# A change to a kernel

A Trainium2 kernel in Tile for eight cores. Each change is traced through the code before it is run; then its result is given, and at the end why.

## The inputs

From the reference program:

~~~python
D_MODEL = 1024
BATCH = 1
SEQ = 512
DEPTH = 1
HEAD_DIM = 64
SSD_HEADS = 16
SSD_D_INNER = SSD_HEADS * HEAD_DIM
SSD_GROUPS = 4
SSD_STATE = 128
SSD_CONV = 4
SSD_CHUNK = 128
CONV_CH = SSD_D_INNER + 2 * SSD_GROUPS * SSD_STATE
ATT_HEADS = 16
ATT_D = ATT_HEADS * HEAD_DIM
DILATED_PATTERNS = ((128, 1), (512, 4), (2048, 16))
MIX_WIDTH = SSD_D_INNER + ATT_D
IN_PROJ_WIDTH = SSD_D_INNER + CONV_CH + SSD_HEADS + 3 * ATT_D
D_FF = 4 * D_MODEL
N_MOD = 6
EPS = 1e-6
kernel_name = 'hybrid_ssd_dilated_attn_block'
_first_inputs = setup_float32
~~~

The reference program's inputs, by name, type and shape, before any split over the cores:

~~~text
x: bfloat16 [1, 512, 1024]
c: bfloat16 [1, 1024]
norm1_w: bfloat16 [1, 1024]
norm2_w: bfloat16 [1, 1024]
w_ada: bfloat16 [1, 1024, 6144]
b_ada: bfloat16 [1, 6144]
w_in: bfloat16 [1, 1024, 6160]
conv_w: bfloat16 [1, 4, 2048]
conv_b: bfloat16 [1, 2048]
dt_bias: bfloat16 [1, 16]
a_log: bfloat16 [1, 16]
d_skip: bfloat16 [1, 16]
ssd_norm_w: bfloat16 [1, 1024]
q_norm_w: bfloat16 [1, 64]
k_norm_w: bfloat16 [1, 64]
attn_norm_w: bfloat16 [1, 1024]
w_out: bfloat16 [1, 2048, 1024]
w_ff1: bfloat16 [1, 1024, 4096]
w_ff2: bfloat16 [1, 4096, 1024]
~~~

## The kernel

This version passes the check below.

~~~python
from concourse import mybir
import concourse.bass as bass
A = mybir.AluOpType
F = mybir.ActivationFunctionType
X = mybir.AxisListType.X
bf = mybir.dt.bfloat16
f32 = mybir.dt.float32
f16 = mybir.dt.float16
i32 = mybir.dt.int32
u16 = mybir.dt.uint16
RG = [list(range(8))]
EPS = 1e-6
NEG = -1.0e30
def input_shard_spec():
    eight = ("core_a", "core_b", "hbm")
    return {
        "ssd_norm_w": (None, eight),
        "attn_norm_w": (None, eight),
        "dt_bias": (None, eight),
        "a_log": (None, eight),
        "d_skip": (None, eight),
        "w_out": (None, None, "hbm"),
        "w_ff1": (None, None, eight),
        "w_ff2": (None, None, "hbm"),
    }
def kernel(tc, ins, outs):
    nc = tc.nc
    V, S, G, T = nc.vector, nc.scalar, nc.gpsimd, nc.tensor
    out = outs[0]
    from contextlib import ExitStack
    es = ExitStack()
    pool = es.enter_context(tc.sbuf_pool(name="sb", bufs=1))
    wk = es.enter_context(tc.sbuf_pool(name="wk", bufs=2))
    ps = es.enter_context(tc.psum_pool(name="ps", bufs=1))
    early = es.enter_context(ExitStack())
    early.enter_context(tc.manual_schedule(engines={mybir.EngineType.PE, mybir.EngineType.DVE, mybir.EngineType.Activation}))
    S.preload_act_table_set("natural_log_exp_and_others")
    def bank(tag, shape=(128, 512), dt=f32, name=None):
        nb = {"big": 3, "tok": 3, "sm": 2}[tag]
        return ps.tile(list(shape), dt, tag=tag, bufs=nb, name=name or tag)
    def after(inst, src):
        tc.add_manual_dep(
            inst.ins, src.ins.name,
            mybir.DependencyInfo(mybir.DependencyClass.Sync, mybir.DependencyReason.DATA),
            reason="hold the load",
        )
    D = nc.sync
    prm = pool.tile([10, 128], bf, name="prm")
    prc = pool.tile([8, 128], bf, name="prc")
    prn = pool.tile([31, 128], bf, name="prn")
    w_ada = ins["w_ada"][0]
    b_ada = ins["b_ada"][0]
    w_in = ins["w_in"][0]
    xin = pool.tile([128, 4, 1024], bf, name="xin", tag="r0")
    def load_x(tb):
        D.dma_start(out=xin[:, tb, :], in_=ins["x"][0, tb * 128 : tb * 128 + 128, :])
    D.dma_start(out=prc[:, :], in_=ins["c"][0].rearrange("(k p) -> k p", p=128))
    for tb in range(4):
        load_x(tb)
    D.dma_start(out=prm[0:8, :], in_=ins["norm1_w"][0].rearrange("(k p) -> k p", p=128))
    pid = D.partition_id()
    c128 = pid * 128
    grp = pid // 2
    wad = pool.tile([128, 8, 256], bf, name="wad", tag="r4")
    D.dma_start(out=wad[:], in_=w_ada[:, bass.ds(pid * 256, 256)].rearrange("(k p) n -> p k n", p=128))
    D.dma_start(out=prm[8:10, :], in_=b_ada[bass.ds(pid * 256, 256)].rearrange("(j n) -> j n", j=2))
    D.dma_start(out=prn[27:31, :], in_=b_ada[bass.ds(pid * 512 + 2048, 512)].rearrange("(j n) -> j n", j=4))
    wch = pool.tile([128, 3, 8, 128], bf, name="wch")
    def load_ch(j, off):
        return D.dma_start(out=wch[:, j, :, :], in_=w_in[:, bass.ds(off, 128)].rearrange("(k p) n -> p k n", p=128))
    wtok = pool.tile([128, 2, 8, 2, 128], bf, name="wtok")
    def load_tok(j, off):
        return D.dma_start(out=wtok[:, j // 2, :, j % 2, :], in_=w_in[:, bass.ds(c128 + off, 128)].rearrange("(k p) n -> p k n", p=128))
    load_tok(0, 3088)
    load_tok(1, 4112)
    cw = ins["conv_w"][0]
    cb_ = ins["conv_b"]
    D.dma_start(out=prn[0:4, :], in_=cw[:, bass.ds(c128, 128)])
    D.dma_start(out=prn[4:8, :], in_=cw[:, bass.ds(grp * 128 + 1024, 128)])
    D.dma_start(out=prn[8:12, :], in_=cw[:, bass.ds(grp * 128 + 1536, 128)])
    D.dma_start(out=prn[12:13, :], in_=cb_[:, bass.ds(c128, 128)])
    D.dma_start(out=prn[13:15, :], in_=cb_[0].rearrange("(s n) -> s n", s=4)[2:4, bass.ds(grp * 128, 128)])
    hpar = pool.tile([128, 3, 2], bf, name="hpar")
    pooled = []
    for o, n_ in ((17, "q_norm_w"), (18, "k_norm_w")):
        pooled.append(G.dma_start(out=prn[o : o + 1, :].rearrange("o (d n) -> o d n", d=2), in_=ins[n_][:, :].unsqueeze(1).to_broadcast([1, 2, 64])))
    pooled.append(G.dma_start(out=prn[15:16, :], in_=ins["ssd_norm_w"][:, :]))
    pooled.append(G.dma_start(out=prn[16:17, :], in_=ins["attn_norm_w"][:, :]))
    pooled.append(G.dma_start(out=prn[19:27, :], in_=ins["norm2_w"][0].rearrange("(k p) -> k p", p=128)))
    for o, n_ in enumerate(("dt_bias", "a_log", "d_skip")):
        pooled.append(G.dma_start(out=hpar[:, o, :], in_=ins[n_][:, :].partition_broadcast(128)))
    held = [load_ch(0, c128 + 1024), load_ch(1, grp * 128 + 2048), load_tok(2, 5136), load_ch(2, grp * 128 + 2560)]
    wdt = pool.tile([128, 8, 2], bf, name="wdt")
    held.append(D.dma_start(out=wdt[:], in_=w_in[:, bass.ds(pid * 2 + 3072, 2)].rearrange("(k p) n -> p k n", p=128)))
    held.append(load_tok(3, 0))
    wae = pool.tile([128, 8, 512], bf, name="wae", tag="r1")
    big = [held[-2], held[-1]]
    for q in range(2):
        big.append(D.dma_start(
            out=wae[:, q * 4 : q * 4 + 4, :],
            in_=w_ada[q * 512 : q * 512 + 512, bass.ds(pid * 512 + 2048, 512)].rearrange("(k p) n -> p k n", p=128),
        ))
    xown = pool.tile([128, 512], bf, name="xown")
    D.dma_start(out=xown[:], in_=ins["x"][0, bass.ds(grp * 128, 128), bass.ds((pid % 2) * 512, 512)])
    wo = [pool.tile([128, 8, 512], bf, name=f"wo{q}") for q in range(2)]
    wov = ins["w_out"][0].rearrange("(k p) n -> p k n", p=128)
    for q in (1, 0):
        for e in range(2):
            big.append(D.dma_start(out=wo[q][:, e * 4 : e * 4 + 4, :], in_=wov[:, q * 8 + e * 4 : q * 8 + e * 4 + 4, :]))
    w1 = pool.tile([128, 8, 512], bf, name="w1")
    w1v = ins["w_ff1"][0].rearrange("(k p) n -> p k n", p=128)
    for e in range(2):
        big.append(D.dma_start(out=w1[:, e * 4 : e * 4 + 4, :], in_=w1v[:, e * 4 : e * 4 + 4, :]))
    w2 = pool.tile([128, 8, 4, 512], bf, name="w2")
    w2v = ins["w_ff2"][0].rearrange("(r j p) n -> p r j n", p=128, j=4)
    for j in range(4):
        for e in range(2):
            big.append(D.dma_start(out=w2[:, e * 4 : e * 4 + 4, j, :], in_=w2v[:, e * 4 : e * 4 + 4, j, :]))
    for a_, b_ in zip(big, big[2:]):
        after(b_, a_)
    idf = pool.tile([128, 128], f32, name="idf")
    G.memset(idf[:], 1.0)
    G.affine_select(out=idf[:], in_=idf[:], pattern=[[-1, 128]], compare_op=A.is_equal, fill=0.0, base=0, channel_multiplier=1)
    idb = pool.tile([128, 128], bf, name="idb")
    V.tensor_copy(idb[:], idf[:])
    idh = pool.tile([128, 128], f16, name="idh")
    V.tensor_copy(idh[:], idf[:])
    eps = pool.tile([128, 1], f32, name="eps")
    V.memset(eps[:], EPS)
    tri = pool.tile([128, 128], f32, name="tri")
    G.memset(tri[:], 1.0)
    G.affine_select(out=tri[:], in_=tri[:], pattern=[[1, 128]], compare_op=A.is_ge, fill=0.0, base=0, channel_multiplier=-1)
    trineg = pool.tile([128, 128], bf, name="trineg")
    trib = pool.tile([128, 128], bf, name="trib")
    V.tensor_copy(trib[:], tri[:])
    V.tensor_scalar(trineg[:], tri[:], -NEG, NEG, op0=A.mult, op1=A.add)
    ssx = pool.tile([128, 4], f32, name="ssx")
    rsx = pool.tile([128, 4], f32, name="rsx")
    xh = pool.tile([128, 4, 1024], f16, name="xh", tag="r2")
    junk = pool.tile([128, 1024], bf, name="junk")
    junk2 = pool.tile([128, 1024], bf, name="junk2", tag="y")
    xT = [bank("tok" if i == 3 else "big", (128, 2, 512), f16, f"xT{i}") for i in range(4)]
    def warm(a_, b_, n_):
        pw = bank("tok", name="pw")
        for i in range(n_):
            T.matmul(pw[:, 0 : b_.shape[1]], a_, b_, start=True, stop=True)
    def x_square(tb):
        if tb != 1:
            S.activation(junk[:], xin[:, tb, :], F.Square, accum_out=ssx[:, tb : tb + 1])
        else:
            V.tensor_tensor_reduce(junk2[:], xin[:, tb, :], xin[:, tb, :], 1.0, 0.0, A.mult, A.add, ssx[:, tb : tb + 1])
    def x_stat(tb):
        S.activation(rsx[:, tb : tb + 1], ssx[:, tb : tb + 1], F.Ln, scale=1.0 / 1024.0, bias=eps[:])
        S.activation(rsx[:, tb : tb + 1], rsx[:, tb : tb + 1], F.Exp, scale=-0.5)
    def x_rest(tb):
        if tb != 2:
            x_stat(tb)
        if tb != 2:
            V.tensor_scalar(xh[:, tb, :], xin[:, tb, :], rsx[:, tb : tb + 1], None, op0=A.mult)
        for k in range(8):
            T.transpose(xT[k // 2][:, k % 2, tb * 128 : tb * 128 + 128], xh[:, tb, k * 128 : k * 128 + 128], idh[:])
    nstream = [0]
    def exchange(dst, src, **kw):
        nstream[0] += 1
        with tc.collective(replica_groups=RG, shared_outs=[dst], sems=1, stream=f"x{nstream[0]}") as cc:
            (recv,) = cc.sems
            inc = cc.remote_dma_broadcast_einops(dst, src, remote_sem=recv, **kw)
            cc.wait_inc(recv, inc, acquire=[dst])
    def allgather(dst, src):
        exchange(dst, src, repeat="R p f -> S p R f")
    def alltoall(dst, src):
        exchange(dst, src, rearrange="R p S f -> S p R f")
    pcp = bank("sm", (128, 64), bf, "pcp")
    T.transpose(pcp[:, 0:8], prc[:, :], idb[0:8, 0:8])
    pa_ = pool.tile([128, 18], f32, name="pa_")
    V.tensor_copy(pa_[:, 0:8], pcp[:, 0:8])
    ce = pool.tile([128, 8], f32, name="ce")
    S.activation(ce[:], pa_[:, 0:8], F.Exp, scale=-1.0)
    V.tensor_scalar(ce[:], ce[:], 1e30, 1.0, op0=A.min, op1=A.add)
    V.reciprocal(ce[:], ce[:])
    ca = pool.tile([128, 8], f16, name="ca")
    V.tensor_tensor(ca[:], ce[:], pa_[:, 0:8], op=A.mult)
    rel = pool.tile([128, 128], i32, name="rel")
    rel_i = G.iota(rel[:], pattern=[[-1, 128]], base=128, channel_multiplier=1)
    for d in pooled:
        after(d, rel_i)
    mi = pool.tile([128, 2, 128], i32, name="mi", tag="tm1")
    V.tensor_scalar(mi[:, 0, :], rel[:], 3, None, op0=A.bitwise_and)
    V.tensor_scalar(mi[:, 1, :], rel[:], 15, None, op0=A.bitwise_and)
    mf = pool.tile([128, 2, 128], f32, name="mf", tag="tm0")
    V.tensor_scalar(mf[:], mi[:], 0.0, None, op0=A.is_equal)
    warm(idb[:], idb[:], 28)
    x_square(0)
    x_square(1)
    x_rest(0)
    x_square(2)
    x_rest(1)
    x_stat(2)
    x_square(3)
    mp = bank("sm", (128, 2), f32, "mp")
    for j in range(2):
        for k in range(8):
            T.matmul(mp[:, j : j + 1], wad[:, k, j * 128 : j * 128 + 128], ca[:, k : k + 1], start=k == 0, stop=k == 7)
    V.tensor_scalar(xh[:, 2, :], xin[:, 2, :], rsx[:, 2:3], None, op0=A.mult)
    T.transpose(pcp[:, 32:42], prm[:, :], idb[0:10, 0:10])
    V.tensor_copy(pa_[:, 8:18], pcp[:, 32:42])
    mo = pool.tile([128, 2], f32, name="mo")
    mo_i = V.tensor_tensor(mo[:], mp[:], pa_[:, 16:18], op=A.add)
    x_rest(2)
    x_rest(3)
    warm(xh[:, 3, 0:128], xh[:, 3, 0:256], 11)
    for d in held:
        after(d, mo_i)
    ma = pool.tile([128, 8, 2], f32, name="ma")
    allgather(ma[:], mo[:])
    mav = ma[:].rearrange("p r j -> p (r j)")
    q0 = pool.tile([128, 512], f16, name="q0")
    q1 = pool.tile([128, 512], f16, name="q1")
    kT = pool.tile([128, 512], f16, name="kT")
    G.memset(q0[64:128, :], 0.0)
    G.memset(q1[0:64, :], 0.0)
    vaug = pool.tile([128, 4, 2, 65], bf, name="vaug")
    G.memset(vaug[:, :, :, 64:65], 1.0)
    u = pool.tile([128, 3, 515], bf, name="u", tag="r5")
    G.memset(u[:, :, 0:3], 0.0)
    pc = pool.tile([128, 31], f32, name="pc")
    diag = pool.tile([128, 12, 128], bf, name="diag", tag="r6")
    wqk = pool.tile([128, 1], f32, name="wqk")
    ncb = pool.tile([128, 3], f32, name="ncb")
    aneg = pool.tile([128, 2], f32, name="aneg")
    dtb = pool.tile([128, 2], f32, name="dtb")
    dsk = pool.tile([128, 2], f32, name="dsk")
    def par_diag(b):
        for i in range(b * 4, b * 4 + 4):
            V.tensor_scalar(diag[:, i, :], idb[:], pc[:, i : i + 1], None, op0=A.mult)
    def par():
        pcq = bank("sm", (128, 64), bf, "pcq")
        T.transpose(pcq[:, 0:31], prn[:, :], idb[0:31, 0:31])
        V.tensor_copy(pc[:], pcq[:, 0:31])
        V.scalar_tensor_tensor(wqk[:], pc[:, 17:18], -0.125, pc[:, 18:19], op0=A.mult, op1=A.mult)
        V.tensor_scalar(ncb[:], pc[:, 12:15], -1.0, None, op0=A.mult)
        S.activation(aneg[:], hpar[:, 1, :], F.Exp)
        V.tensor_scalar(aneg[:], aneg[:], -1.0, None, op0=A.mult)
        V.tensor_copy(dtb[:], hpar[:, 0, :])
        V.tensor_copy(dsk[:], hpar[:, 2, :])
    g1 = pool.tile([128, 8], f32, name="g1")
    V.scalar_tensor_tensor(g1[:], mav[:, 8:16], 1.0, pa_[:, 8:16], op0=A.add, op1=A.mult)
    h1 = pool.tile([128, 8, 512], f16, name="h1", tag="r3")
    for k in (0, 2, 6, 1, 3, 4, 7, 5):
        src = xT[k // 2][:, k % 2, :]
        if k in (2, 3, 7):
            S.activation(h1[:, k, :], src, F.Identity, bias=mav[:, k : k + 1], scale=g1[:, k : k + 1])
        else:
            V.tensor_scalar(h1[:, k, :], src, g1[:, k : k + 1], mav[:, k : k + 1], op0=A.mult, op1=A.add)
    act = pool.tile([128, 3, 512], bf, name="act")
    ses = {}
    def ch_proj(b):
        pu = bank("big", name="pu")
        for k in range(8):
            T.matmul(pu[:], wch[:, b, k, :], h1[:, k, :], start=k == 0, stop=k == 7)
        if b != 1:
            S.copy(u[:, b, 3:515], pu[:])
        else:
            V.tensor_copy(u[:, b, 3:515], pu[:])
    def ch_conv(b):
        pv = bank("big", name="pv")
        for i in range(4):
            T.matmul(pv[:], diag[:, b * 4 + i, :], u[:, b, i : i + 512], start=i == 0, stop=i == 3)
        se = wk.tile([128, 512], f32, name="se", tag="w2k", bufs=3)
        S.activation(se[:], pv[:], F.Exp, bias=ncb[:, b : b + 1], scale=-1.0)
        V.tensor_scalar(se[:], se[:], 1e18, None, op0=A.min)
        ses[b] = (pv, se)
    def ch_silu(b):
        pv, se = ses[b]
        S.activation(se[:], se[:], F.Ln, bias=1.0)
        S.activation(se[:], se[:], F.Exp, scale=-1.0)
        V.scalar_tensor_tensor(act[:, b, :], pv[:], pc[:, 12 + b : 13 + b], se[:], op0=A.add, op1=A.mult)
    relf = pool.tile([128, 128], f32, name="relf")
    V.tensor_copy(relf[:], rel[:])
    cnt = pool.tile([128, 3, 128], f32, name="cnt", tag="yo")
    V.tensor_tensor(cnt[:, 0, :], mf[:, 0, :], mf[:, 1, :], op=A.add)
    V.scalar_tensor_tensor(cnt[:, 1, :], relf[:], 128.0, cnt[:, 0, :], op0=A.is_le, op1=A.add)
    V.tensor_scalar(cnt[:, 2, :], cnt[:, 0, :], 1.0, None, op0=A.add)
    V.scalar_tensor_tensor(cnt[:, 2, :], relf[:], 128.0, cnt[:, 2, :], op0=A.is_ge, op1=A.mult)
    mask = pool.tile([128, 4, 128], f32, name="mask")
    lc = pool.tile([128, 3, 128], f32, name="lc", tag="hst")
    V.tensor_scalar(lc[:], cnt[:], 1.0, None, op0=A.max)
    S.activation(lc[:], lc[:], F.Ln)
    V.tensor_scalar(cnt[:], cnt[:], 0.0, -NEG, op0=A.is_equal, op1=A.mult)
    V.tensor_tensor(mask[:, 1:4, :], cnt[:], lc[:], op=A.subtract)
    V.tensor_copy(mask[:, 0, :], mask[:, 1, :])
    dts = pool.tile([128, 4, 2], f32, name="dts")
    dta = pool.tile([128, 4, 2], f32, name="dta")
    dtt = pool.tile([128, 4, 2], f32, name="dtt")
    dtp = pool.tile([128, 2, 4, 2], bf, name="dtp")
    nacs = pool.tile([128, 4, 2], f32, name="nacs")
    eacs = pool.tile([128, 4, 2], f32, name="eacs")
    last = pool.tile([128, 4, 2], f32, name="last")
    lm = pool.tile([128, 2, 512], f32, name="lm", tag="r4")
    dec = pool.tile([128, 4, 2], f32, name="dec")
    cdec = pool.tile([128, 4, 2], f32, name="cdec")
    def dt_proj():
        ptd = bank("sm", (128, 8), f32, "ptd")
        for tb in range(4):
            for k in range(8):
                T.matmul(ptd[:, tb * 2 : tb * 2 + 2], h1[:, k, tb * 128 : tb * 128 + 128], wdt[:, k, :], start=k == 0, stop=k == 7)
        V.tensor_tensor(dts[:], ptd[:].rearrange("p (t h) -> p t h", h=2), dtb[:].unsqueeze(1).to_broadcast([128, 4, 2]), op=A.add)
        V.tensor_scalar(dtt[:], dts[:], -1.0, None, op0=A.mult)
        V.tensor_tensor(dtt[:], dtt[:], dts[:], op=A.min)
        S.activation(dtt[:], dtt[:], F.Exp)
        S.activation(dtt[:], dtt[:], F.Ln, bias=1.0)
        V.scalar_tensor_tensor(dts[:], dts[:], 0.0, dtt[:], op0=A.max, op1=A.add)
        V.tensor_tensor(dta[:], dts[:], aneg[:].unsqueeze(1).to_broadcast([128, 4, 2]), op=A.mult)
        V.tensor_copy(dtp[:, 0], dta[:])
        V.tensor_tensor(dtp[:, 1], dta[:], dtp[:, 0], op=A.subtract)
    def decay():
        pac = bank("sm", (128, 8), f32, "pac")
        for e in range(2):
            T.matmul(pac[:], trib[:], dtp[:, e].rearrange("p t h -> p (t h)"), start=e == 0, stop=e == 1)
        prs = []
        for h in range(2):
            pr_ = bank("tok", (128, 4, 128), f32, "pr_")
            for c in range(4):
                for e in range(2):
                    T.matmul(pr_[:, c, :], dtp[:, e, c, h : h + 1].to_broadcast([128, 128]), trib[:], start=e == 0, stop=False)
                T.matmul(pr_[:, c, :], idb[:], trineg[:], start=False, stop=True)
            prs.append(pr_)
        V.tensor_scalar(nacs[:].rearrange("p t h -> p (t h)"), pac[:], -1.0, None, op0=A.mult)
        S.activation(eacs[:].rearrange("p t h -> p (t h)"), pac[:], F.Exp)
        for h in range(2):
            V.tensor_copy(last[:, :, h], prs[h][:, :, 127])
            for c in range(4):
                S.activation(lm[:, h, c * 128 : c * 128 + 128], prs[h][:, c, :], F.Exp, bias=nacs[:, c, h : h + 1])
        V.tensor_tensor(dec[:], last[:], nacs[:], op=A.add)
        S.activation(dec[:], dec[:], F.Exp)
        S.activation(cdec[:], last[:], F.Exp)
    zg = pool.tile([128, 4, 128], bf, name="zg")
    ze = pool.tile([128, 4, 128], f32, name="ze", tag="ze")
    zr = pool.tile([128, 4, 128], bf, name="zr")
    rq = pool.tile([128, 2, 8], f32, name="rq")
    qks = {}
    def tok_mm(pt, tb, w, k, first, last):
        T.matmul(pt[:, tb % 2, :], h1[:, k, tb * 128 : tb * 128 + 128], wtok[:, w, k].rearrange("p a b -> p (a b)"), start=first, stop=last)
    def qk_proj():
        pts = [bank("tok", (128, 2, 256), f32, "pt") for g in range(2)]
        ks = (0, 2, 6, 3, 1, 4, 7, 5)
        for e in range(2):
            for k in ks:
                for g in range(2):
                    tok_mm(pts[g], g * 2 + e, 0, k, k == ks[0], k == ks[-1])
        for g in range(2):
            ptv = pts[g][:].rearrange("p e n -> p (e n)")
            sq = wk.tile([128, 8, 64], f32, name="sq", tag="w2k", bufs=3)
            S.activation(sq[:].rearrange("p a b -> p (a b)"), ptv, F.Square, scale=0.125)
            V.tensor_reduce(rq[:, g, :], sq[:], axis=X, op=A.add)
            S.activation(rq[:, g, :], rq[:, g, :], F.Ln, bias=eps[:])
            S.activation(rq[:, g, :], rq[:, g, :], F.Exp, scale=-0.5)
            qk = wk.tile([128, 8, 64], f16, name="qk")
            V.tensor_tensor(
                qk[:], ptv.rearrange("p (a b) -> p a b", a=8),
                rq[:, g, :].unsqueeze(2).to_broadcast([128, 8, 64]), op=A.mult,
            )
            qks[g] = qk
    def qk_tr(g):
        sl = slice(g * 256, g * 256 + 256)
        qkf = qks[g][:].rearrange("p (e w a) b -> p e w (a b)", e=2, w=2)
        ptr = bank("sm", (128, 2, 256), f16, "ptr")
        for w in range(2):
            for e in range(2):
                T.transpose(ptr[:, w, e * 128 : e * 128 + 128], qkf[:, e, w, :], idh[:])
        V.tensor_scalar(kT[:, sl], ptr[:, 1, :], wqk[:], None, op0=A.mult)
        V.tensor_copy(q0[0:64, sl], ptr[0:64, 0, :])
        V.tensor_copy(q1[64:128, sl], ptr[64:128, 0, :])
    def vz_proj(g):
        pt = bank("tok", (128, 2, 256), f32, "pt")
        for tb in (2 * g, 2 * g + 1):
            for k in range(8):
                tok_mm(pt, tb, 1, k, k == 0, k == 7)
        V.tensor_copy(vaug[:, 2 * g : 2 * g + 2, :, 0:64], pt[:, :, 0:128].rearrange("p e (h d) -> p e h d", h=2))
        S.activation(ze[:, 2 * g : 2 * g + 2, :], pt[:, :, 128:256], F.Exp, scale=-1.0)
        S.copy(zr[:, 2 * g : 2 * g + 2, :], pt[:, :, 128:256])
    def z_silu():
        V.tensor_scalar(ze[:], ze[:], 1e18, None, op0=A.min)
        S.activation(ze[:], ze[:], F.Ln, bias=1.0)
        S.activation(ze[:], ze[:], F.Exp, scale=-1.0)
        G.tensor_tensor(zg[:], zr[:], ze[:], op=A.mult)
    ob = pool.tile([128, 4, 128], bf, name="ob")
    send_a = pool.tile([128, 8, 130], u16, name="send_a")
    ssa = pool.tile([128, 4], f32, name="ssa")
    nmx = pool.tile([128, 8], f32, name="nmx")
    rden = pool.tile([128, 4, 2], f32, name="rden")
    at = {}
    def att_a(i):
        qb, h = i // 2, i % 2
        W = (qb + 1) * 128
        sp = bank("tok", name="sp")
        T.matmul(sp[:, 0:W], (q0, q1)[h][:, qb * 128 : qb * 128 + 128], kT[:, 0:W], start=True, stop=True)
        sm = wk.tile([128, 512], f32, name="smk", tag="w2k", bufs=3)
        V.tensor_tensor_reduce(
            sm[:, 0:W], sp[:, 0:W], mask[:, 3 - qb :, :].rearrange("p a b -> p (a b)"),
            1.0, 3.0e38, A.add, A.min, nmx[:, i : i + 1],
        )
        pr = wk.tile([128, 512], bf, name="pr", bufs=3)
        S.activation(pr[:, 0:W], sm[:, 0:W], F.Exp, bias=nmx[:, i : i + 1], scale=-1.0)
        at[i] = pr
    def att_c(i):
        qb = i // 2
        pr = at[i]
        pT = bank("big", (128, 4, 128), bf, "pT")
        for kb in range(qb + 1):
            T.transpose(pT[:, kb, :], pr[:, kb * 128 : kb * 128 + 128], idb[:])
        pTs = wk.tile([128, 4, 128], bf, name="pTs", bufs=3)
        V.tensor_copy(pTs[:, 0 : qb + 1, :], pT[:, 0 : qb + 1, :])
        at[i] = pTs
    def att_d(i):
        qb, h = i // 2, i % 2
        if h == 0:
            at["po"] = bank("sm", (128, 2, 65), f32, "po")
        po = at["po"]
        for kb in range(qb + 1):
            T.matmul(po[:, h, :], at[i][:, kb, :], vaug[:, kb, h, :], start=kb == 0, stop=kb == qb)
        if h == 1:
            V.reciprocal(rden[:, qb, :], po[:, :, 64])
            V.tensor_tensor(
                ob[:, qb, :].rearrange("p (h d) -> p h d", h=2), po[:, :, 0:64],
                rden[:, qb, :].unsqueeze(2).to_broadcast([128, 2, 64]), op=A.mult,
            )
            S.activation(junk[:, 0:128], ob[:, qb, :], F.Square, accum_out=ssa[:, qb : qb + 1])
    def att_step(t):
        if t < 8:
            att_a(t)
        if 1 <= t < 9:
            att_c(t - 1)
        if 2 <= t:
            att_d(t - 2)
    def pack(send, tok, ss, wcol, name):
        for d in range(2):
            G.tensor_copy(send[:].rearrange("p (t d) f -> p t d f", d=2)[:, :, d, 128:130].bitcast(f32), ss[:].unsqueeze(2))
        yT = bank("big", (128, 4, 128), bf, name)
        for tb in range(4):
            T.transpose(yT[:, tb, :], tok[:, tb, :], idb[:])
        sv = send[:].rearrange("p (t d) f -> p t d f", d=2)
        V.tensor_scalar(sv[:, :, 0, 0:128].bitcast(bf), yT[:], wcol, None, op0=A.mult)
        S.activation(sv[:, :, 1, 0:128].bitcast(bf), yT[:], F.Copy, scale=wcol)
    recv_a = pool.tile([128, 8, 130], u16, name="recv_a")
    recv_s = pool.tile([128, 8, 130], u16, name="recv_s")
    xst = pool.tile([128, 4, 2, 64], bf, name="xst")
    xsb = pool.tile([128, 4, 2, 64], bf, name="xsb")
    xdt = pool.tile([128, 4, 2, 64], bf, name="xdt")
    xdd = pool.tile([128, 4, 2, 64], bf, name="xdd")
    Bt = pool.tile([128, 3, 128], bf, name="Bt")
    M = pool.tile([128, 2, 4, 128], bf, name="M", tag="M")
    hst = pool.tile([128, 3, 128], f32, name="hst", tag="hst")
    hsb = pool.tile([128, 3, 128], bf, name="hsb")
    y = pool.tile([128, 4, 2, 64], f32, name="y", tag="y")
    yo = pool.tile([128, 3, 2, 64], f32, name="yo", tag="yo")
    yb = pool.tile([128, 4, 128], bf, name="yb")
    sss = pool.tile([128, 4], f32, name="sss")
    send_s = pool.tile([128, 8, 130], u16, name="send_s")
    def ssd_x():
        pxs = bank("big", (128, 4, 128), bf, "pxs")
        for c in range(4):
            T.transpose(pxs[:, c, :], act[:, 0, c * 128 : c * 128 + 128], idb[:])
        V.tensor_copy(xsb[:], pxs[:].rearrange("p c (h d) -> p c h d", h=2))
        V.tensor_tensor(xdt[:], xsb[:], dts[:].unsqueeze(3).to_broadcast([128, 4, 2, 64]), op=A.mult)
        G.tensor_tensor(xdd[:, 0:3], xdt[:, 0:3], dec[:, 0:3].unsqueeze(3).to_broadcast([128, 3, 2, 64]), op=A.mult)
        for h in range(2):
            G.tensor_scalar(xst[:, :, h, :], xsb[:, :, h, :], dsk[:, h : h + 1], None, op0=A.mult)
    def ssd_b():
        pB = bank("big", (128, 3, 128), bf, "pB")
        for c in range(3):
            T.transpose(pB[:, c, :], act[:, 1, c * 128 : c * 128 + 128], idb[:])
        V.tensor_copy(Bt[:], pB[:])
    def ssd_m():
        pcb = bank("big", (128, 4, 128), f32, "pcb")
        for c in range(4):
            T.matmul(pcb[:, c, :], act[:, 1, c * 128 : c * 128 + 128], act[:, 2, c * 128 : c * 128 + 128], start=True, stop=True)
        for h in range(2):
            V.tensor_tensor(M[:, h], pcb[:], lm[:, h, :].rearrange("p (c l) -> p c l", c=4), op=A.mult)
    def ssd_h():
        pst = bank("big", (128, 3, 128), f32, "pst")
        for c in range(3):
            T.matmul(pst[:, c, :], Bt[:, c, :], xdd[:, c].rearrange("p h d -> p (h d)"), start=True, stop=True)
        V.tensor_copy(hst[:, 0, :], pst[:, 0, :])
        for c in (1, 2):
            for h in range(2):
                hs = slice(h * 64, h * 64 + 64)
                V.scalar_tensor_tensor(hst[:, c, hs], hst[:, c - 1, hs], cdec[:, c, h : h + 1], pst[:, c, hs], op0=A.mult, op1=A.add)
        G.tensor_copy(hsb[:], hst[:])
    pys = []
    def ssd_d():
        pyd = bank("big", (128, 4, 128), f32, "pyd")
        for c in range(4):
            T.matmul(pyd[:, c, :], idb[:], xst[:, c].rearrange("p h d -> p (h d)"), start=True, stop=False)
            for h in range(2):
                T.matmul(pyd[:, c, h * 64 : h * 64 + 64], M[:, h, c, :], xdt[:, c, h, :], start=False, stop=h == 1)
        pys.append(pyd)
    def ssd_o():
        pyo = bank("big", (128, 3, 128), f32, "pyo")
        for c in range(3):
            T.matmul(pyo[:, c, :], act[:, 2, (c + 1) * 128 : (c + 2) * 128], hsb[:, c, :], start=True, stop=True)
        V.tensor_tensor(yo[:], pyo[:].rearrange("p c (h d) -> p c h d", h=2), eacs[:, 1:4].unsqueeze(3).to_broadcast([128, 3, 2, 64]), op=A.mult)
        V.tensor_tensor(y[:, 1:4], pys[0][:, 1:4, :].rearrange("p c (h d) -> p c h d", h=2), yo[:], op=A.add)
    def ssd_y():
        V.tensor_tensor(yb[:, 0, :], pys[0][:, 0, :], zg[:, 0, :], op=A.mult)
        V.tensor_tensor(yb[:, 1:4, :], y[:, 1:4].rearrange("p c h d -> p c (h d)"), zg[:, 1:4, :], op=A.mult)
        for c in range(4):
            jk = junk[:, 128 * (c + 1) : 128 * (c + 2)]
            if c % 2:
                S.activation(jk, yb[:, c, :], F.Square, accum_out=sss[:, c : c + 1])
            else:
                V.tensor_tensor_reduce(jk, yb[:, c, :], yb[:, c, :], 1.0, 0.0, A.mult, A.add, sss[:, c : c + 1])
        pack(send_s, yb, sss, pc[:, 15:16], "yT")
        alltoall(recv_s[:], send_s[:])
    mb = pool.tile([128, 8, 4], f32, name="mb")
    mbv = mb[:].rearrange("p r j -> p (r j)")
    def mods():
        mp2 = bank("sm", (128, 4), f32, "mp2")
        for j in range(4):
            for k in range(8):
                T.matmul(mp2[:, j : j + 1], wae[:, k, j * 128 : j * 128 + 128], ca[:, k : k + 1], start=k == 0, stop=k == 7)
        mo2 = pool.tile([128, 4], f32, name="mo2")
        V.tensor_tensor(mo2[:], mp2[:], pc[:, 27:31], op=A.add)
        allgather(mb[:], mo2[:])
    qk_proj()
    par()
    early.close()
    for b in range(3):
        par_diag(b)
    qk_tr(0)
    ch_proj(0)
    qk_tr(1)
    att_step(0)
    dt_proj()
    ch_proj(1)
    ch_conv(0)
    att_step(1)
    decay()
    vz_proj(0)
    ch_silu(0)
    att_step(2)
    ch_proj(2)
    ssd_x()
    ch_conv(1)
    att_step(3)
    ch_silu(1)
    ch_conv(2)
    mods()
    att_step(4)
    vz_proj(1)
    ch_silu(2)
    ssd_b()
    att_step(5)
    ssd_m()
    ssd_h()
    att_step(6)
    z_silu()
    ssd_d()
    ssd_o()
    att_step(7)
    ssd_y()
    att_step(8)
    att_step(9)
    pack(send_a, ob, ssa, pc[:, 16:17], "oT")
    alltoall(recv_a[:], send_a[:])
    vpid = nc.vector.partition_id()
    half = vpid % 2
    g2a = pool.tile([128, 8], f32, name="g2a")
    V.scalar_tensor_tensor(g2a[:], mbv[:, 16:24], 1.0, pc[:, 19:27], op0=A.add, op1=A.mult)
    g2 = pool.tile([128, 4], f32, name="g2")
    V.tensor_copy(g2[:], g2a[:, bass.ds(half * 4, 4)])
    mh = pool.tile([128, 2, 4], f16, name="mh")
    V.tensor_copy(mh[:, 0, :], mbv[:, bass.ds(half * 4, 4)])
    V.tensor_copy(mh[:, 1, :], mbv[:, bass.ds(half * 4 + 24, 4)])
    sh2 = pool.tile([128, 8], f16, name="sh2")
    V.tensor_copy(sh2[:], mbv[:, 8:16])
    gbc = pool.tile([128, 2, 512], f32, name="gbc")
    for j in range(2):
        pg = bank("tok", (128, 4, 128), f32, "pg")
        for q in range(4):
            T.matmul(pg[:, q, :], mh[:, j, q : q + 1].to_broadcast([128, 128]), idh[:], start=True, stop=True)
        S.copy(gbc[:, j, :], pg[:].rearrange("p a b -> p (a b)"))
    late = es.enter_context(ExitStack())
    late.enter_context(tc.manual_schedule(engines={mybir.EngineType.PE, mybir.EngineType.DVE, mybir.EngineType.Activation}))
    def bcast(dst, vec, name):
        n_ = vec.shape[1]
        hl = pool.tile([128, 2, n_], bf, name=name)
        V.tensor_copy(hl[:, 0, :], vec)
        V.tensor_tensor(hl[:, 1, :], vec, hl[:, 0, :], op=A.subtract)
        for g in range(n_):
            for e in range(2):
                T.matmul(dst[:, g, :], hl[:, e, g : g + 1].to_broadcast([128, 128]), idb[:], start=e == 0, stop=e == 1)
    rs = pool.tile([128, 4], f32, name="rs")
    V.tensor_reduce(rs[:], recv_s[:, :, 128:130].bitcast(f32).rearrange("p (g d) o -> p g (d o)", d=2), axis=X, op=A.add)
    S.activation(rs[:], rs[:], F.Ln, scale=1.0 / 256.0, bias=eps[:])
    S.activation(rs[:], rs[:], F.Exp, scale=-0.5)
    warm(idb[:], mask[:, 1:3, :].rearrange("p a b -> p (a b)").bitcast(bf), 3)
    prb = bank("tok", (128, 4, 128), f32, "prb")
    bcast(prb, rs[:], "rsp")
    yn = pool.tile([128, 8, 128], bf, name="yn")
    pb = bank("big", name="pb")
    for g in range(4):
        V.tensor_tensor(yn[:, 2 * g : 2 * g + 2, :], recv_s[:, 2 * g : 2 * g + 2, 0:128].bitcast(bf), prb[:, g, :].unsqueeze(1).to_broadcast([128, 2, 128]), op=A.mult)
        for r in (2 * g, 2 * g + 1):
            T.matmul(pb[:], yn[:, r, :], wo[0][:, r, :], start=r == 0, stop=r == 7)
    ra = pool.tile([128, 1], f32, name="ra")
    V.tensor_reduce(ra[:], recv_a[:, :, 128:130].bitcast(f32).rearrange("p r o -> p (r o)"), axis=X, op=A.add)
    S.activation(ra[:], ra[:], F.Ln, scale=1.0 / 1024.0, bias=eps[:])
    S.activation(ra[:], ra[:], F.Exp, scale=-0.5)
    ga = pool.tile([128, 512], f32, name="ga", tag="M")
    V.tensor_scalar(ga[:], gbc[:, 0, :], ra[:], None, op0=A.mult)
    xn1 = pool.tile([128, 512], f32, name="xn1", tag="ze")
    V.tensor_tensor(xn1[:], pb[:], gbc[:, 0, :], op=A.mult)
    V.tensor_tensor(xn1[:], xn1[:], xown[:], op=A.add)
    pas = [bank("big", (128, 256), f32, f"pa{n}") for n in range(2)]
    for n in range(2):
        for r in range(8):
            T.matmul(pas[n][:], recv_a[:, r, 0:128].bitcast(bf), wo[1][:, r, n * 256 : n * 256 + 256], start=r == 0, stop=r == 7)
    xn = pool.tile([128, 512], f32, name="xn")
    xb = pool.tile([128, 512], bf, name="xb")
    xs2 = pool.tile([128, 2], f32, name="xs2")
    send_x = [pool.tile([128, 256 + 2 * n], u16, name=f"send_x{n}") for n in range(2)]
    recv_x = [pool.tile([128, 8, 256 + 2 * n], u16, name=f"recv_x{n}", tag=("r0", "r2")[n]) for n in range(2)]
    tms = [pool.tile([128, 256], f32, name=f"tm{n}", tag=f"tm{n}") for n in range(2)]
    for n in range(2):
        nsl = slice(n * 256, n * 256 + 256)
        V.tensor_tensor(tms[n][:], pas[n][:], ga[:, nsl], op=A.mult)
        V.tensor_tensor(xb[:, nsl], tms[n][:], xn1[:, nsl], op=A.add)
        px = bank("tok", (128, 2, 128), bf, "px")
        for q in range(2):
            T.transpose(px[:, q, :], xb[:, n * 256 + q * 128 : n * 256 + q * 128 + 128], idb[:])
        S.activation(junk[:, nsl], xb[:, nsl], F.Square, accum_out=xs2[:, n : n + 1])
        V.tensor_tensor(
            send_x[n][:, 0:256].bitcast(bf).rearrange("p (q t) -> p q t", q=2), px[:],
            g2[:, 2 * n : 2 * n + 2].unsqueeze(2).to_broadcast([128, 2, 128]), op=A.mult,
        )
        if n == 1:
            V.tensor_tensor(send_x[1][:, 256:258].bitcast(f32), xs2[:, 0:1], xs2[:, 1:2], op=A.add)
        allgather(recv_x[n][:], send_x[n][:])
    pbb = bank("tok", name="pbb")
    for k in range(8):
        T.matmul(pbb[:], sh2[:, k : k + 1].to_broadcast([128, 128]), w1[:, k, :], start=k == 0, stop=k == 7)
    bB = pool.tile([128, 512], f16, name="bB")
    S.copy(bB[:], pbb[:])
    for n in range(2):
        nsl = slice(n * 256, n * 256 + 256)
        G.tensor_tensor(xn[:, nsl], tms[n][:], xn1[:, nsl], op=A.add)
    xg = [recv_x[n][:, :, 0:256].bitcast(bf).rearrange("p (t d) (q c) -> p d q t c", d=2, q=2) for n in range(2)]
    recv_h = [pool.tile([128, 8, 128], bf, name=f"recv_h{j}", tag=f"r{3 + j}") for j in range(4)]
    send_h = [pool.tile([128, 4, 2, 128], bf, name=f"send_h{j}") for j in range(4)]
    def ff_bias(j):
        T.matmul(pfs[j][:], bB[:, j * 128 : j * 128 + 128], dgr[:].rearrange("p t c -> p (t c)"), start=False, stop=True)
    pfs = [bank("tok" if j == 3 else "big", name="pf") for j in range(4)]
    for n in range(2):
        if n == 1:
            r2 = pool.tile([128, 4], f32, name="rr2")
            V.tensor_reduce(r2[:], recv_x[1][:, :, 256:258].bitcast(f32).rearrange("p (t d) o -> p t (d o)", d=2), axis=X, op=A.add)
            S.activation(r2[:], r2[:], F.Ln, scale=1.0 / 1024.0, bias=eps[:])
            ri = pool.tile([128, 4], f32, name="ri")
            S.activation(ri[:], r2[:], F.Exp, scale=0.5)
            rsq = pool.tile([128, 4], f32, name="rsq")
            S.activation(rsq[:], r2[:], F.Exp, scale=-1.0)
            dgr = pool.tile([128, 4, 128], f16, name="dgr")
            for t in range(4):
                V.tensor_scalar(dgr[:, t, :], idh[:], ri[:, t : t + 1], None, op0=A.mult)
            rown = pool.tile([128, 1], f32, name="rown")
            V.tensor_copy(rown[:], rsq[:, bass.ds(vpid // 2, 1)])
            gr = pool.tile([128, 512], f32, name="gr", tag="y")
            V.tensor_scalar(gr[:], gbc[:, 1, :], rown[:], None, op0=A.mult)
        for j in range(4):
            for m, (d, q) in enumerate(((0, 0), (0, 1), (1, 0), (1, 1))):
                k = d * 4 + n * 2 + q
                T.matmul(pfs[j][:], w1[:, k, j * 128 : j * 128 + 128], xg[n][:, d, q], start=n == 0 and m == 0, stop=False)
            if n == 1:
                ff_bias(j)
    def ff_out(j):
        V.tensor_copy(send_h[j][:, :, 1, :], send_h[j][:, :, 0, :])
        alltoall(recv_h[j][:], send_h[j][:].rearrange("p t d c -> p (t d) c"))
    for j in range(4):
        rl = wk.tile([128, 512], f32, name="rl", tag="w2k", bufs=3)
        rlv = rl[:].rearrange("p (t c) -> p t c", t=4)
        if j % 2 == 0:
            S.activation(rl[:], pfs[j][:], F.Relu)
            V.tensor_tensor(send_h[j][:, :, 0, :], rlv, rlv, op=A.mult)
        else:
            V.tensor_scalar(rl[:], pfs[j][:], 0.0, None, op0=A.max)
            S.activation(send_h[j][:, :, 0, :], rlv, F.Square)
        ff_out(j)
    cols = ((0, 256), (256, 128), (384, 128))
    pz = [bank(("tok", "tok", "sm")[n], (128, w), f32, f"pz{n}") for n, (o, w) in enumerate(cols)]
    ov = out[0].rearrange("(t p) (h m c) -> p t h m c", p=128, h=2, m=2)
    allp = [pool.tile([128, 8, 256], bf, name=f"allp{m}", tag=("r1", "r0")[m]) for m in range(2)]
    first = []
    for n, (o, w) in enumerate(cols):
        for j in range(4):
            for r in range(8):
                T.matmul(pz[n][:], recv_h[j][:, r, :], w2[:, r, j, o : o + w], start=j == 0 and r == 0, stop=j == 3 and r == 7)
        t2 = wk.tile([128, w], f32, name="t2", tag=f"t2{w}")
        V.tensor_tensor(t2[:], pz[n][:], gr[:, o : o + w], op=A.mult)
        part = wk.tile([128, w], bf, name="part", tag=f"part{w}")
        p_i = V.tensor_tensor(part[:], t2[:], xn[:, o : o + w], op=A.add)
        m = o // 256
        allgather(allp[m][:, :, o % 256 : o % 256 + w], part[:])
        if n != 1:
            for h in range(2):
                eng = (nc.sync, nc.scalar)[h]
                d = eng.dma_start(out=ov[:, :, h, m, :], in_=allp[m][:].rearrange("p (t h) c -> p t h c", h=2)[:, :, h, :])
                if n == 0:
                    first.append(d)
    for d in first:
        after(d, p_i)
    es.close()
~~~

## The check

Each version is built for the chip and then run in the instruction-level simulator with its race detector on. The run must end, and the outputs must be finite and agree with the reference within bounds. A version can fail by a data race, a semaphore race, a deadlock, NaN or inf, wrong values, a read of memory that it has not written, or a refusal by the build. The simulator fills memory that was never written with NaN and refuses most reads of bytes that still belong to an earlier tile. Tile gives a tile its slot at its first write; tiles of one tag take their slots in the order in which the code first writes them, while other ready work may be reordered; a deadlock over slots is found when the kernel is built.

## Change 1, to the kernel above

~~~diff
--- before.py
+++ after.py
@@ -252,6 +252,8 @@
             S.activation(h1[:, k, :], src, F.Identity, bias=mav[:, k : k + 1], scale=g1[:, k : k + 1])
         else:
             V.tensor_scalar(h1[:, k, :], src, g1[:, k : k + 1], mav[:, k : k + 1], op0=A.mult, op1=A.add)
+    par_diag(1)
+    par_diag(2)
     act = pool.tile([128, 3, 512], bf, name="act")
     ses = {}
     def ch_proj(b):
@@ -275,6 +277,8 @@
         S.activation(se[:], se[:], F.Ln, bias=1.0)
         S.activation(se[:], se[:], F.Exp, scale=-1.0)
         V.scalar_tensor_tensor(act[:, b, :], pv[:], pc[:, 12 + b : 13 + b], se[:], op0=A.add, op1=A.mult)
+    par()
+    par_diag(0)
     relf = pool.tile([128, 128], f32, name="relf")
     V.tensor_copy(relf[:], rel[:])
     cnt = pool.tile([128, 3, 128], f32, name="cnt", tag="yo")
@@ -523,10 +527,7 @@
         V.tensor_tensor(mo2[:], mp2[:], pc[:, 27:31], op=A.add)
         allgather(mb[:], mo2[:])
     qk_proj()
-    par()
     early.close()
-    for b in range(3):
-        par_diag(b)
     qk_tr(0)
     ch_proj(0)
     qk_tr(1)
~~~

### Trace

1. Hunks in order.
   - Hunk 1 adds `par_diag(1)` and `par_diag(2)` after the `h1` loop. It touches `diag` (tag `r6`), `idb` and `pc`, on the vector engine.
   - Hunk 2 adds `par()` and `par_diag(0)` after the definition of `ch_silu`. It touches `pcq` (PSUM tag `sm`), `prn`, `idb`, `pc`, `wqk`, `ncb`, `hpar`, `aneg`, `dtb`, `dsk` and `diag`.
   - Hunk 3 removes `par()` after `qk_proj()`, and the loop `for b in range(3): par_diag(b)` after `early.close()`.

2. Names at hunk 1. `def par_diag(b)` and `def par()` stand above `g1`, and `pc`, `diag` and `idb` are created above them. The two calls therefore resolve in Python, and no name is missing.

3. What hunk 1 executes. `par_diag(1)` runs `for i in range(4, 8)`, and each trip issues `V.tensor_scalar(diag[:, i, :], idb[:], pc[:, i : i + 1], None, op0=A.mult)`.
   - First trip: i=4 writes `diag[:, 4, :]` and reads the scalar `pc[:, 4:5]`.
   - Middle trip: i=7 reads `pc[:, 7:8]`.
   - `par_diag(2)` runs i=8 to 11, the last trip reading `pc[:, 11:12]`.
   - The operands are legal: bf16 input and output in SBUF, and an fp32 [128, 1] pointer scalar in SBUF.

4. Who writes `pc[:, 4:12]` before that read? The tile is created by `pc = pool.tile([128, 31], f32, name="pc")`. A search for writes finds one line only: `V.tensor_copy(pc[:], pcq[:, 0:31])`, inside `par()`. Defining `par` emits nothing. In the changed text its only call is in hunk 2, after the `h1` loop, after `act` and after the definitions of `ch_proj`, `ch_conv` and `ch_silu`. The eight reads of hunk 1 are thus traced before any write of `pc`.

5. Could scheduling put the write first? The reads and the writing copy are all on the vector engine. The block `tc.manual_schedule(engines={PE, DVE, Activation})` is still open, since `early.close()` comes after `qk_proj()`. The name suggests code order for those engines, though its implementation is not printed. Dependency tracking follows the traced accesses: a write traced after a read becomes a write-after-read edge, which holds the copy behind the reads. No edge makes the reads wait for the later copy, so no schedule hands them the parameters.

6. What do those reads meet? A tile gets its slot at its first write, and `pc` has none yet. If an address is given regardless, its bytes under this name are unwritten: NaN fill, or bytes of another tile. Either way this is a read of memory never written. Whether the builder stops on it before the simulator is not shown in the printed lines. If it went on, `diag[:, 4:12, :]` would be garbage, and nothing rewrites it: hunk 2 calls only `par_diag(0)`, i=0 to 3. `ch_conv(1)` and `ch_conv(2)` would multiply by it through `T.matmul(pv[:], diag[:, b * 4 + i, :], ...)`.

7. `par_diag(0)` in hunk 2 comes right after `par()`, so `pc[:, 0:4]` has been written. The pair is a same-engine read-after-write, for which the Trainium skill's VectorE page says that the pipeline drain is not a visibility fence. Tile tracks the tile accesses and generates the wait. This part closes.

8. Does moving `par()` disturb the `sm` slots? Before the move, first writes of that tag go `pcp`, `mp`, `pcq`, `ptr`. `qk_proj` takes only `tok` banks, so the order stays. With two buffers, `pcq` reuses the bank of `pcp`, whose last reader is `V.tensor_copy(pa_[:, 8:18], pcp[:, 32:42])`, earlier in the code. No cycle arises.

9. Does the earlier `T.transpose(pcq[:, 0:31], prn[:, :], ...)` wait on something behind it? The `prn` loads have no dependency on `qk_proj`; those in `pooled` wait on `rel_i`, a GPSIMD iota issued much earlier, and the rest stand early on the sync queue. `hpar` is in `pooled` too. It can cost time on TensorE but cannot hang.

10. Removed lines: the later readers of `pc`, `wqk`, `dtb`, `aneg`, `ncb` and `dsk` (`qk_tr`, `dt_proj`, `ch_conv`, `ch_silu`, `ssd_x` and others) all still follow `par()`. Slot `r6` is next taken by `recv_h3`, far later. These close.

11. Weighing. One fault stands and it is certain: the reads of `pc[:, 4:12]` precede the only write of `pc`. It is met at the first added vector instruction, ahead of any NaN in an output. A builder stop over a tile read before it has a slot is the main alternative. The forecast is a failure by reading memory that was never written.

Verdict before the run: it reads memory that it has not written, or goes out of bounds (chance of passing: 2 in 100).

### Result

The version read memory that it had not written, or went out of bounds.

~~~text
concourse.bass_interp.WorkerFailure: Worker process crashed during simulation: 1 (exit code 1), 2 (exit code 1), 3 (exit code 1), 4 (exit code 1), 5 (exit code 1), 6 (exit code 1), 7 (exit code 1), 8 (exit code 1)
Worker 1 raised RuntimeError: Attempt to read data for sbuf tensor pc_337 (id: 46) accessed memory that's uninitialized
(The other workers' errors are in this exception's `raised`, and on stderr.)
~~~

## Trying a fix

Steps 4 and 6 found it: `pc` in the message is the parameter tile, read by `par_diag(1)` before `par()` writes it. Worker 1 names `pc_337` (id 46). All eight workers crash with exit code 1. `par()` must precede the first `par_diag`.

~~~diff
--- before.py
+++ after.py
@@ -253,4 +253,5 @@
         else:
             V.tensor_scalar(h1[:, k, :], src, g1[:, k : k + 1], mav[:, k : k + 1], op0=A.mult, op1=A.add)
+    par()
     par_diag(1)
     par_diag(2)
@@ -278,5 +279,4 @@
         S.activation(se[:], se[:], F.Exp, scale=-1.0)
         V.scalar_tensor_tensor(act[:, b, :], pv[:], pc[:, 12 + b : 13 + b], se[:], op0=A.add, op1=A.mult)
-    par()
     par_diag(0)
     relf = pool.tile([128, 128], f32, name="relf")
~~~

`par()` now writes all 31 columns of `pc` before the twelve `diag` writes read columns 0 to 11. The `sm` tiles are still first written in the order `pcp`, `mp`, `pcq`, `ptr`, and `pcp` has no reader left by then. The loads of `prn` and `hpar` wait on nothing behind `par()`. A hidden fault could only come from the earlier place in the manual schedule, and none is visible there. Chance of passing: 95 in 100.

The patched version passed the check.

The pass confirms that calling `par()` ahead of every `par_diag` cures the fault. The patched version was not run on a chip. Nothing of the change is given up: no instruction is issued between the two hunks' places, so the order is that of the change except that `par()` now leads the three `par_diag` calls. Moving `par_diag(1)` and `par_diag(2)` behind the later `par()` would mend it too.

## Why change 1 failed

The rule that decides the case is that a read traced before the only write of its tile gets no edge from that write. It comes from the code's order plus the check's ban on reading unwritten memory. The passing kernel was protected by calling `par()` before its `par_diag` loop.

A chip would be harmed, by the code (not run): `diag[:, 4:12, :]` would hold products of leftover bytes, nothing recomputes it, and `ch_conv(1)` and `ch_conv(2)` multiply by it.

The trace in hindsight. The cause was reached. Steps 4 and 5 decided it and hold: step 4 placed the only call that writes `pc` after the new reads, and step 5 saw that no schedule could supply the values. The result settles step 6's doubt: the build let the early read through, and the simulator stopped on it. Step 5 leaned on the name of `tc.manual_schedule`, whose implementation is not printed, but its conclusion did not need it. The closures of steps 7 to 10 for the earlier `par()` and `par_diag(0)` agree with the pass of the patched version, which issues `par()` ahead of all three `par_diag` calls.

To carry over. When a change moves helper calls such as `par()` and `par_diag` to different places, find the one line that writes each tile they read and check that its call is traced before every moved reader; defining the helper earlier issues nothing.
